# A change to a kernel

A Trainium2 kernel in raw Bass. Each change is traced through the code before it is run; then its result is given, and at the end why.

## The inputs

From the reference program:

~~~python
D_MODEL = 1024
BATCH = 1
SEQ = 128
DEPTH = 2
DEC_BATCH = 1
DEC_SEQ = 512
PAST_LEN = 128
GRID_W = 64
N_MIXERS = 2
N_RET_LAYERS = (DEPTH + 1) // 2
N_MLA_LAYERS = DEPTH // 2
RET_HEADS = 4
RET_DK = D_MODEL // RET_HEADS
RET_DV = 2 * RET_DK
RET_QK_WIDTH = RET_HEADS * RET_DK
RET_V_WIDTH = RET_HEADS * RET_DV
RET_CHUNK = 128
MLA_HEADS = 8
MLA_NOPE = 128
MLA_ROPE = 64
MLA_V = 128
MLA_Q_LORA = 384
MLA_KV_LORA = 256
ROPE_BASE = 10000.0
Q_BLOCK = 128
N_EXPERTS = 16
EC_CAPACITY_FACTOR = 2
EXPERT_FF = 1024
NORM_EPS = 1e-6
kernel_name = "hybrid_retention_mla_ec_diffusion_step"
~~~

The reference program's inputs, by name, type and shape:

~~~text
x_prompt: float32 [1, 128, 1024]
x_sample: float32 [1, 512, 1024]
state_ret_fwd: float32 [1, 1, 4, 256, 512]
state_ret_bwd: float32 [1, 1, 4, 256, 512]
cache_mla_ckv: float32 [1, 1, 128, 256]
cache_mla_krope: float32 [1, 1, 128, 64]
c: float32 [1, 1024]
c_ctx: float32 [1024]
ada_w: float32 [2, 1024, 6144]
ada_b: float32 [2, 6144]
norm_pre: float32 [2, 2, 1024]
norm_post: float32 [2, 2, 1024]
ret_w_in: float32 [1, 1024, 6144]
ret_decay_fwd: float32 [1, 4]
ret_decay_bwd: float32 [1, 4]
ret_w_out: float32 [1, 2048, 1024]
mla_w_in: float32 [1, 1024, 704]
mla_q_norm: float32 [1, 384]
mla_kv_norm: float32 [1, 256]
mla_w_q_b: float32 [1, 384, 1536]
mla_w_kv_b: float32 [1, 256, 2048]
mla_w_out: float32 [1, 1024, 1024]
moe_w_router: float32 [2, 1024, 16]
moe_w_gate: float32 [2, 16, 1024, 1024]
moe_w_up: float32 [2, 16, 1024, 1024]
moe_w_down: float32 [2, 16, 1024, 1024]
~~~

## The kernel

This version passes the check below. Parts that the changes do not touch are left out, as marked.

~~~python
from contextlib import ExitStack
import concourse.bass as bass
# ... lines 3 to 8 stand in the diff
P = 128
D = 1024
KD = D // P
NLAT = 4
NT = 5
LAT = NLAT * P
TOK = NT * P
# ... lines 16 to 18 left out
HALF = 512
SLOT = 4096
HEADS = 4
DK, DV = 256, 512
NE = 16
PAIRS = NE // 2
CAP = 64
CAPP = 16
ROWS = CAP + CAPP
MH = 8
QL, KVL, ROPE = 384, 256, 64
# ... lines 30 to 32 left out
UP, DOWN = 8, 4
PART = UNIT // 2
UNITS = NE * (UP + DOWN)
RAWS, SPLITS = 4, 6
AHEAD = SPLITS - 1
EPS = 1e-6
ATT_SCALE = float((128 + ROPE) ** -0.5)
class Chain:
    def __init__(self, eng, sem):
        self.eng, self.sem, self.base, self.n = eng, sem, 0, 0
    def link(self, ins):
        self.n += 1
        ins.then_inc(self.sem, 1)
        self.eng.wait_ge(self.sem, self.base + self.n)
    def enter(self, i, first, per):
        self.saved, self.per, self.turns_n = self.n, per, 0
        self.base, self.n = (i - first) * per + self.saved, 0
    def leave(self, turns):
        assert self.n == self.per, (self.n, self.per)
        self.base, self.n = 0, self.saved + turns * self.per
def trunk(nc, a, o, STAGE=9):
    ctx = ExitStack()
    with ctx:
        def sb(name, shape, stack=None, dt=F32):
            return (stack or ctx).enter_context(nc.sbuf_tensor(name, shape, dt))
        def sem(name):
            return ctx.enter_context(nc.semaphore(name))
# ... lines 60 to 64 left out
        B1 = sb("B1", [P, NT, D])
        B2 = sb("B2", [P, KD * TOK])
        GATE = sb("GATE", [P, 2, D])
        IDENT = sb("IDENT", [P, P])
        ONES = sb("ONES", [P, P])
        ADA = sb("ADA", [P, DEPTH, 6, KD, 2])
# ... lines 71 to 80 stand in the diff
        with ExitStack() as heads_memory:
            sb("OTHERS", [P, 6 * SLOT + 7552], heads_memory)
            ADA_LO = sb("ADA_LO", [P, 2, HALF], heads_memory, F32R)
        with ExitStack() as mixture_memory:
            RAW_W = sb("RAW_W", [P, RAWS, UNIT], mixture_memory)
            W_HI = sb("W_HI", [P, SPLITS, PART], mixture_memory, F32R)
            W_LO = sb("W_LO", [P, SPLITS, PART], mixture_memory, F32R)
            XET_HI = sb("XET_HI", [P, 2, KD, ROWS], mixture_memory, F32R)
# ... lines 89 to 96 stand in the diff
        HT = B2[:].rearrange("p (k t) -> p k t", k=KD)
        YB2 = B2[:].rearrange("p (t d) -> p t d", t=NT)
        ps = ctx.enter_context(nc.psum_tensor("ps", [P, 8, HALF], F32))
# ... lines 100 to 106 stand in the diff
        NHALF = small(NT)
# ... lines 108 to 114 stand in the diff
        def carve(tensor, width):
            at = [0]
            def take(*shape):
                n = 1
                for s in shape:
                    n *= s
                at[0] += n
                assert at[0] <= width, (at[0], width)
                view = tensor[:, at[0] - n:at[0]]
                if len(shape) == 2:
                    return view.rearrange("p (a b) -> p a b", a=shape[0])
                if len(shape) == 3:
                    return view.rearrange("p (a b c) -> p a b c", a=shape[0], b=shape[1])
                if len(shape) == 4:
                    return view.rearrange("p (a b c e) -> p a b c e", a=shape[0], b=shape[1], c=shape[2])
                return view
            return take
        take = carve(REGION, 8960)
        RAW = take(3, P)
        AROW = take(2, HALF)
        take = carve(REGION, 7552)
        STATE = take(2, HALF)
        QT, KT = take(2, TOK), take(2, TOK)
# ... lines 138 to 143 left out
        take = carve(WLAST, 2 * SLOT)
# ... lines 145 to 151 left out
        take = carve(HEADS_BUF[:], 2 * D)
        QX = take(2, 2, 2, P)
        YN = take(2, HALF)
        DTMP = QX.rearrange("p a b c e -> p (a b c e)")[:, 0:896]
# ... lines 156 to 171 stand in the diff
        KNT = take(2, NK * P)
        QNT = take(2, TOK)
        VP = take(D)
# ... lines 175 to 177 left out
        CKC = take(KVL)
# ... lines 179 to 184 left out
        take = carve(WLAST, 2 * SLOT)
        LATN = take(NT, WIN)
# ... lines 187 to 196 left out
        const_ready = sem("const_ready")
# ... lines 198 to 206 left out
        nt_ss, nt_rstd, nt_xn, nt_tr = sem("nt_ss"), sem("nt_rstd"), sem("nt_xn"), sem("nt_tr")
        nt_evd, nt_eva = sem("nt_evd"), sem("nt_eva")
        gate_diag, gate_mm, gate_ev = sem("gate_diag"), sem("gate_mm"), sem("gate_ev")
# ... lines 210 to 212 left out
        lu_ready, lg_ready, te_ready, dec_ready = sem("lu_ready"), sem("lg_ready"), sem("te_ready"), sem("dec_ready")
# ... lines 214 to 223 left out
        MA = {n: sem("att_" + n) for n in MLAN}
        def act_copy(out, in_, scale=1.0):
            return nc.scalar.activation(out, in_, ACT.Copy, scale=scale)
        NPRE, NPOST, COND, QN, KVN = 0, 32, 64, 80, 83
        COLS = 85
        def norm_col(kind, layer, sub):
            at = (NPRE if kind == "pre" else NPOST) + (layer * 2 + sub) * KD
            return NCOL[:, at:at + KD]
        def scale_col(layer, sub, k, c):
# ... lines 233 to 243 stand in the diff
        def first_part(p, first):
            base, place = first_unit(p, first)
            return 2 * base, 2 * place
        def turn_units(p, first):
            up = lambda e: [(e, w, q) for q in range(4) for w in range(2)]
            down = lambda e: [(e, 2, q) for q in range(4)]
# ... lines 250 to 259 stand in the diff
            return step * h + at
        ada_w = a["ada_w"].rearrange("l (k p) n -> l p k n", p=P)
# ... lines 262 to 273 left out
        def _(sp):
# ... lines 275 to 319 left out
            sp.wait_ge(ada2_used, 40 * HEADS)
            sp.dma_start(X[:, 0:3, :], a["x_sample"][0, 0:3 * P, :].rearrange("(t p) d -> p t d", p=P)).then_inc(x_back, 16)
            sp.wait_ge(yt_mm, NT * HEADS)
            sp.dma_start(X[:, 3, :], a["x_sample"][0, 3 * P:4 * P, :]).then_inc(x_in, 16)
            sp.dma_start(X[:, NLAT, :], a["x_prompt"][0]).then_inc(x_in, 16)
            def mix_load(layer, base, place, i, unit, fresh):
                e, w, q = unit
                if not fresh:
                    sp.wait_ge(MS_["lo"], 2 * (layer * UNITS + base + i - RAWS + 1))
# ... lines 329 to 341 stand in the diff
                    mix_turn(layer, p, False)
                for q in range(4):
                    mix_load(layer, 24 * PAIRS - 4, 20, q, (NE - 1, 2, q), False)
            def mla_loads():
                sp.wait_ge(MS_["lo"], 2 * UNITS)
# ... lines 347 to 375 left out
            for t in range(NT):
                sp.wait_ge(x_ready, NT * (n_x - 1) + t + 1)
                dst = o["y_sample"][0, t * P:(t + 1) * P, :] if t < NLAT else o["y_prompt"][0]
# ... lines 379 to 381 left out
        def _(pool):
            chain = Chain(pool, pool_chain)
            chain.link(nc.gpsimd.memset(IDENT[:], 0.0))
            nc.gpsimd.affine_select(out=IDENT[:], in_=IDENT[:], compare_op=ALU.not_equal, fill=1.0,
                                    base=0, pattern=[[-1, P]], channel_multiplier=1).then_inc(const_ready, 1)
            nc.gpsimd.memset(ONES[:], 1.0).then_inc(const_ready, 1)
# ... lines 388 to 394 stand in the diff
            pool.wait_ge(ada_mm, ADA_FIRST)
            nc.gpsimd.iota(DIFF, [[1, 896]], base=-384, channel_multiplier=-1, **kw).then_inc(const_ready, 1)
# ... lines 397 to 426 left out
            def mix_pool(layer):
                pool.wait_ge(MS_["lg_mm"], layer + 1)
# ... lines 429 to 434 stand in the diff
                        norm_rstd(2, t - 2)
            if STAGE >= 2:
# ... lines 437 to 448 left out
        def _(act):
# ... lines 450 to 503 left out
            def ret_head(h, first, last):
# ... lines 505 to 540 left out
                for j in range(4):
# ... lines 542 to 546 left out
                    dst = o[("state_fwd", "state_bwd")[j // 2]].rearrange("a b h (m p) e -> (a b h) m p e", p=P)
# ... lines 548 to 558 left out
            for j in range(4):
                act.wait_ge(st_out[j], 16 * HEADS)
            def mix_act(layer):
# ... lines 562 to 568 stand in the diff
                    for i in range(lo, hi):
                        unit = (place + i) // 2
                        act.wait_ge(raw_in[unit % RAWS], 16 * (UNITS // RAWS * layer + unit // RAWS + 1) + 2 * (base - place))
                        if place + i >= SPLITS:
                            act.wait_ge(MS_["used"], b["used"] + base + i - SPLITS + 1)
                        at = i % 2 * PART
                        act_copy(W_HI[:, (place + i) % SPLITS], RAW_W[:, unit % RAWS, at:at + PART]).then_inc(MS_["hi"], 1)
                def sil(e, done):
                    act.wait_ge(MS_["used"], b["used"] + done)
                    nc.scalar.activation(HID[0:ROWS, :].rearrange("p (a n) -> p a n", a=2), ps[0:ROWS, 0:2, :], ACT.Silu).then_inc(MS_["sil"], 1)
                def hidden(e, done):
                    act.wait_ge(MS_["used"], b["used"] + done)
# ... lines 581 to 604 stand in the diff
                    base, place = first_part(p, first)
                    up_a, down_b, up_b, down_a = turn_parts(first)
                    at = AHEAD
                    def split_until(done):
# ... lines 609 to 614 stand in the diff
                        split_until(up_a + 2)
                        split_tokens(p + 1, 0, base + up_a)
# ... lines 617 to 625 stand in the diff
                        split_until(up_b + 2)
# ... lines 627 to 641 stand in the diff
                    if not layer:
                        norm_squares(n + 1, t - 2, x_ready, NT * n + t - 1)
                act.wait_ge(x_ready, NT * (n + 1))
            def mla_act():
# ... lines 646 to 654 left out
                for kt in range(NK):
                    act.wait_ge(MA["kv_tr"], kt + 1)
                    for c in range(2):
                        dst, src = KVT[:, c, kt * P:(kt + 1) * P], ps[:, 6 + kt % 2, c * P:(c + 1) * P]
# ... lines 659 to 718 left out
        def _(dve):
# ... lines 720 to 753 left out
                return V_.tensor_tensor(g, g, norm_col("post", layer, sub).unsqueeze(2).to_broadcast([P, KD, 2]), ALU.mult)
# ... lines 755 to 881 left out
            def mix_dve(layer):
# ... lines 883 to 886 left out
                dve.wait_ge(MS_["lgt"], b["lgt"] + 1)
                chain.link(V_.tensor_reduce(MX, logits, AX, ALU.max))
                V_.tensor_tensor(LGS, logits, MX.unsqueeze(2).to_broadcast([P, NT, NE]), ALU.subtract).then_inc(MS_["lgs"], 1)
                dve.wait_ge(MS_["ex"], b["ex"] + 1)
                chain.link(V_.tensor_reduce(RC, LGS, AX, ALU.add))
                chain.link(V_.reciprocal(RC, RC))
                V_.tensor_tensor(AFF, LGS, RC.unsqueeze(2).to_broadcast([P, NT, NE]), ALU.mult).then_inc(MS_["aff"], 1)
# ... lines 894 to 913 stand in the diff
                        slot, at = (place + i) % SPLITS, i % 2 * PART
                        V_.tensor_tensor(W_LO[:, slot], RAW_W[:, (place + i) // 2 % RAWS, at:at + PART],
                                         W_HI[:, slot].bitcast(F32), ALU.subtract).then_inc(MS_["lo"], 1)
                def rest_of(out, src, hi):
                    return V_.tensor_tensor(out, src, hi.bitcast(F32), ALU.subtract)
                def hidden_lo(e):
                    for half in range(2):
# ... lines 921 to 957 stand in the diff
                    V_.tensor_tensor(hid, hid, ps[0:ROWS, 2:4, :], ALU.mult).then_inc(MS_["h"], 1)
                def accumulate(pair, tiles):
                    for t in tiles:
                        for half in range(2):
# ... lines 962 to 973 stand in the diff
                dve.wait_ge(MS_["zero"], b["zero"] + 1)
                def turn(p, first, last):
                    base, place = first_part(p, first)
                    up_a, down_b, up_b, down_a = turn_parts(first)
                    at = AHEAD
                    def split_until(done):
# ... lines 980 to 993 stand in the diff
                        split_until(up_a + 3)
                        split_tokens(p + 1, 0)
# ... lines 996 to 1004 stand in the diff
                    split_until(up_b)
                    hidden(2 * p + 1)
                    if not last:
                        split_until(up_b + 3)
# ... lines 1009 to 1026 stand in the diff
                    if not layer:
                        normalise(n + 1, t - 2)
                dve.wait_ge(x_ready, NT * (n + 1))
# ... lines 1030 to 1103 left out
        def _(pe):
            T = nc.tensor
            def mm(out, lhsT, rhs, first, last):
                return T.matmul(out, lhsT, rhs, start=first, stop=last)
            def tr(out, in_, n=P):
                return T.transpose(out, in_, IDENT[0:n, 0:n])
# ... lines 1110 to 1263 left out
            pe.wait_ge(st_ev, 4 * HEADS)
            def mix_pe(layer):
                b = {n: layer * v for n, v in per_layer.items()}
                pe.wait_ge(wr_in, 16 * (layer + 1))
                for k in range(KD):
                    mm(ps[0:NE, 0, :], WR[:, k, :], HT[:, k, 0:LAT], k == 0, k == KD - 1)
                for k in range(KD):
                    last = mm(ps[0:NE, 1, 0:P], WR[:, k, :], HT[:, k, LAT:TOK], k == 0, k == KD - 1)
# ... lines 1272 to 1297 stand in the diff
                    for i, (x, w) in enumerate(((0, W_HI), (0, W_LO), (1, W_HI))):
                        for half in range(2):
                            last = mm(ps[0:ROWS, out + half, :], tokens[x][:, k, :], w[:, slot, half * HALF:(half + 1) * HALF],
                                      k == 0 and i == 0, k == KD - 1 and i == 2)
                    last.then_inc(MS_["used"], 1)
                def up(n, place, par, lo, hi):
                    tokens = (XET_HI[:, par], XET_LO[:, par])
                    for i in range(lo, hi):
                        part(n + i, place + i, 2 * (i // 2 % 2), tokens, i // 4 * 2 + i % 2)
# ... lines 1307 to 1309 left out
                def hidden_tr(e):
                    pe.wait_ge(MS_["h"], b["h"] + e + 1)
                    for c in range(KD):
# ... lines 1313 to 1376 stand in the diff
                    pe.wait_ge(MS_["t_lo"], b["t_lo"] + 4 * p + 2)
                    if not first:
                        pe.wait_ge(MS_["y_lo"], b["y_lo"] + 2 * p)
                    down(base + up_b, place + up_b, 0, 4)
                    if not first:
                        pe.wait_ge(MS_["c_ev"], b["c_ev"] + 10 * p)
# ... lines 1383 to 1387 left out
                turn(PAIRS - 1, False, True)
                base, place = first_part(PAIRS, False)
# ... lines 1390 to 1396 stand in the diff
                combine(PAIRS - 1, range(NT))
            def mla_pe():
# ... lines 1399 to 1536 left out
    grid, half = 64, ROPE // 2
# ... lines 1538 to 1561 left out
~~~

## The check

Each version is built for the chip and then run in the instruction-level simulator with its race detector on. The run must end, and the outputs must be finite and agree with the reference within bounds. A version can fail by a data race, a semaphore race, a deadlock, NaN or inf, wrong values, a read of memory that it has not written, or a refusal by the build. The simulator fills memory that was never written with NaN and refuses most reads of bytes that still belong to an earlier tile.

## Change 1, to the kernel above

~~~diff
--- before.py
+++ after.py
@@ -3,6 +3,7 @@
 from concourse import mybir
 F32 = mybir.dt.float32
 F32R = mybir.dt.float32r
+U32 = mybir.dt.uint32
 ALU = mybir.AluOpType
 ACT = mybir.ActivationFunctionType
 AX = mybir.AxisListType.X
@@ -71,10 +72,12 @@
         NCOL = sb("NCOL", [P, 88])
         BCOL = sb("BCOL", [P, DEPTH, 48])
         CS = sb("CS", [P, 2, NLAT, ROPE])
-        SLOTNO = sb("SLOTNO", [P, CAP])
         STEP1 = sb("STEP1", [P, LAT])
+        WR = sb("WR", [P, KD, NE])
+        IDX = sb("IDX", [P, ROWS], dt=U32)
+        ROWI = sb("ROWI", [P, PAIRS], dt=U32)
         COND_HL = sb("COND_HL", [P, KD, 4], dt=F32R)
-        SMALL = sb("SMALL", [P, 144])
+        SMALL = sb("SMALL", [P, 145])
         with ExitStack() as mixer_memory:
             W = sb("W", [P, 6, SLOT], mixer_memory)
             REGION = sb("REGION", [P, 8960], mixer_memory)
@@ -89,8 +92,7 @@
             XET_LO = sb("XET_LO", [P, 2, KD, ROWS], mixture_memory, F32R)
             HTE_HI = sb("HTE_HI", [P, KD, ROWS], mixture_memory, F32R)
             HTE_LO = sb("HTE_LO", [P, KD, ROWS], mixture_memory, F32R)
-            CT_HI = sb("CT_HI", [P, NT, P], mixture_memory, F32R)
-            CT_LO = sb("CT_LO", [P, NT, P], mixture_memory, F32R)
+            CT = sb("CT", [P, NT, P], mixture_memory, F32R)
             YE_HI = sb("YE_HI", [P, 2, D], mixture_memory, F32R)
             YE_LO = sb("YE_LO", [P, 2, D], mixture_memory, F32R)
             MIXREG = sb("MIXREG", [P, 3 * TOK], mixture_memory)
@@ -100,7 +102,7 @@
         small_at = [0]
         def small(n):
             small_at[0] += n
-            assert small_at[0] <= 144
+            assert small_at[0] <= 145
             return SMALL[:, small_at[0] - n:small_at[0]]
         SSN, MSN, RSTDN = small(NT), small(NT), small(NT)
         SSU, MSU, RSTDU = small(NT), small(NT), small(NT)
@@ -108,7 +110,7 @@
         LG = small(8)
         NLGB, LGB513 = small(4), small(4)
         LU, LV, LW = small(8), small(8), small(8)
-        TPOS = small(2)
+        TPOS = small(3)
         KDEC = small(2)
         BST, MV, RV, RSY = small(6), small(2 * NT), small(NT), small(NT)
         EPSC, IDLE = small(1), small(1)
@@ -156,16 +158,22 @@
         HID = MIXREG[:, 0:D]
         take = carve(GATE[:].rearrange("p c d -> p (c d)"), 2 * D)
         XET = take(2, KD, ROWS)
-        OH = take(NT, 2, CAP)
-        take = carve(STEP1, LAT)
-        WR = take(KD, NE)
+        OHP = take(NE, CAPP)
         AFF = take(NT, NE)
-        POST = take(NT, NE)
         LGS = take(NT, NE)
         MX = take(NT)
         RC = take(NT)
-        M8 = take(8)
-        WK, SEL, POS = (MIXREG[:, i * TOK:(i + 1) * TOK] for i in range(3))
+        RG = take(2, PAIRS)
+        PRG = take(2, PAIRS)
+        take = carve(MIXREG[:], 3 * TOK)
+        WK, LT = take(TOK), take(TOK)
+        PICK = take(2, ROWS)
+        PM = take(NE, CAPP)
+        take = carve(B1[:].rearrange("p t d -> p (t d)"), NLAT * D)
+        XG = take(D)
+        take(D)
+        XETP = take(KD, NE, CAPP)
+        xn_rows = nc.dram_tensor("xn_rows", [LAT, D], F32).ap()
         take = carve(REGION, 8960)
         KVT = take(2, NK * P)
         KRT = take(NK * P)
@@ -233,11 +241,11 @@
             return ADA[:, layer, 3 * sub + 1, k, c:c + 1]
         def shift_col(layer, sub, k, c):
             return ADA[:, layer, 3 * sub, k, c:c + 1]
-        MIXN = ("lg_mm", "lt_ev", "lgt", "lgs", "ex", "aff", "afft", "pos_tr", "post", "oh", "ohg",
-                "hi", "lo", "used", "xh", "xl", "t_lo", "y_lo", "ct_lo", "sil", "h", "t_mm", "t_ev", "y_ev",
-                "ct_mm", "ct_ev", "c_mm", "c_ev", "x_mm", "xt_ev", "zero")
+        MIXN = ("lg_mm", "lt_ev", "lgt", "lgs", "ex", "aff", "afft", "pick", "pick_tr", "rows", "ohp", "xp_mm", "xp_ev",
+                "hi", "lo", "used", "xh", "xl", "t_lo", "y_lo", "sil", "h", "t_mm", "t_ev", "y_ev",
+                "xg_tr", "xt_ev", "xtp", "ct", "c_mm", "c_ev", "zero")
         MS_ = {n: sem("mix_" + n) for n in MIXN}
-        wr_in = sem("wr_in")
+        wr_in, xn_out, xg_in = sem("wr_in"), sem("xn_out"), sem("xg_in")
         raw_in = [sem(f"raw_in{s}") for s in range(RAWS)]
         def first_unit(p, first):
             return (0, 0) if first else (24 * p - 4, 20)
@@ -250,10 +258,9 @@
             return up(0) + up(1) + down(0) if first else up(2 * p) + down(2 * p - 1) + up(2 * p + 1) + down(2 * p)
         def turn_parts(first):
             return (2 * UP, 2 * UP, 4 * UP, 4 * UP + 2 * DOWN) if first else (2 * UP, 2 * UP + 2 * DOWN, 4 * UP + 2 * DOWN, 4 * UP + 4 * DOWN)
-        per_layer = dict(lg_mm=1, lt_ev=1, lgt=1, lgs=1, ex=1, aff=1, afft=1, pos_tr=1, post=1, oh=PAIRS, ohg=PAIRS,
-                         hi=2 * UNITS, lo=2 * UNITS, used=2 * UNITS, xh=2 * PAIRS, xl=2 * PAIRS, t_lo=2 * NE, y_lo=NE, ct_lo=2 * PAIRS, sil=NE, h=NE, t_mm=2 * NE,
-                         t_ev=2 * NE, y_ev=NE, ct_mm=2 * PAIRS, ct_ev=2 * PAIRS, c_mm=10 * PAIRS,
-                         c_ev=10 * PAIRS, x_mm=3 * PAIRS, xt_ev=3 * PAIRS, zero=1)
+        per_layer = dict(lg_mm=1, lt_ev=1, lgt=1, lgs=1, ex=1, aff=1, afft=1, pick=2, pick_tr=2, rows=1, ohp=1, xp_mm=2, xp_ev=2,
+                         hi=2 * UNITS, lo=2 * UNITS, used=2 * UNITS, xh=2 * PAIRS, xl=2 * PAIRS, t_lo=2 * NE, y_lo=NE, sil=NE, h=NE, t_mm=2 * NE,
+                         t_ev=2 * NE, y_ev=NE, xg_tr=PAIRS, xt_ev=PAIRS, xtp=PAIRS, ct=PAIRS, c_mm=10 * PAIRS, c_ev=10 * PAIRS, zero=1)
         ADA_TILES = [(0, 2, 4), (0, 2, 5), (1, 3, 0), (1, 3, 1), (1, 3, 2)]
         def ada2_chunk(h, t):
             _, step, at = ADA_TILES[t]
@@ -329,13 +336,20 @@
                 src = a[("moe_w_gate", "moe_w_up", "moe_w_down")[w]][layer].rearrange("e (q k p) n -> e q p k n", p=P, k=2)
                 slot = (place + i) % RAWS
                 sp.dma_start(RAW_W[:, slot].rearrange("p (k n) -> p k n", k=2), src[bass.ds(e, 1)][0, q]).then_inc(raw_in[slot], 16)
+            def store_rows(layer):
+                for t in range(NLAT):
+                    sp.wait_ge(nt_xn, NT * (2 * layer + 1) + t + 1)
+                    sp.dma_start(xn_rows[t * P:(t + 1) * P, :], B1[:, t, :]).then_inc(xn_out, 16)
             def mix_turn(layer, p, first):
                 base, place = first_unit(p, first)
                 for i, unit in enumerate(turn_units(p, first)):
+                    if first and i == RAWS:
+                        store_rows(layer)
                     mix_load(layer, base, place, i, unit, first and i < RAWS)
             def mix_all(layer):
-                sp.wait_ge(*((MS_["lg_mm"], layer) if layer else (dec_ready, 5 * HEADS)))
-                sp.dma_start(WR, a["moe_w_router"][layer].rearrange("(k p) e -> p k e", p=P)).then_inc(wr_in, 16)
+                if layer:
+                    sp.wait_ge(MS_["lg_mm"], layer)
+                sp.dma_start(WR[:], a["moe_w_router"][layer].rearrange("(k p) e -> p k e", p=P)).then_inc(wr_in, 16)
                 sp.wait_ge(*((MA["mo_mm"], 2 * NT) if layer else (v_mm, NT * HEADS)))
                 mix_turn(layer, 0, True)
                 with sp.Fori(1, PAIRS) as p:
@@ -388,7 +402,7 @@
             nc.gpsimd.memset(EPSC, EPS).then_inc(const_ready, 1)
             nc.gpsimd.memset(NHALF, -0.5).then_inc(const_ready, 1)
             kw = dict(allow_small_or_imprecise_dtypes=True)
-            nc.gpsimd.iota(SLOTNO[:], [[1, CAP]], base=1, channel_multiplier=0, **kw).then_inc(const_ready, 1)
+            nc.gpsimd.iota(TPOS[:, 2:3], [[1, 1]], base=1, channel_multiplier=1, **kw).then_inc(const_ready, 1)
             nc.gpsimd.iota(STEP1[:], [[1, LAT]], base=1, channel_multiplier=0, **kw).then_inc(const_ready, 1)
             nc.gpsimd.iota(TPOS[:, 0:1], [[1, 1]], base=P - 1, channel_multiplier=-1, **kw).then_inc(const_ready, 1)
             nc.gpsimd.iota(TPOS[:, 1:2], [[1, 1]], base=0, channel_multiplier=1, **kw).then_inc(const_ready, 1)
@@ -429,6 +443,36 @@
                 nc.gpsimd.memset(YB2, 0.0)
                 nc.gpsimd.memset(YE_HI[:, 1].bitcast(F32), 0.0)
                 nc.gpsimd.memset(YE_LO[:, 1].bitcast(F32), 0.0).then_inc(MS_["zero"], 1)
+                b = {n: layer * v for n, v in per_layer.items()}
+                def fetch_rows(pair):
+                    if pair:
+                        pool.wait_ge(MS_["xg_tr"], b["xg_tr"] + pair)
+                    nc.gpsimd.indirect_dma_start(out=XG, out_offset=None, in_=xn_rows,
+                                                 in_offset=bass.IndirectOffsetOnAxis(ap=ROWI[:, pair:pair + 1], axis=0)).then_inc(xg_in, 16)
+                def prompt_columns(pair):
+                    if pair:
+                        pool.wait_ge(MS_["xl"], b["xl"] + 2 * pair)
+                    for e in range(2):
+                        last = nc.gpsimd.tensor_copy(XET[:, e, :, CAP:ROWS], XETP[:, :, 2 * pair + e, :])
+                    last.then_inc(MS_["xtp"], 1)
+                def combine_rows(pair):
+                    if pair:
+                        pool.wait_ge(MS_["c_mm"], b["c_mm"] + 10 * pair)
+                    nc.gpsimd.tensor_scalar(CT[:, 0:NLAT, :].rearrange("p t n -> p (t n)"), STEP1[:], RG[:, 0, pair:pair + 1], None, ALU.is_equal)
+                    nc.gpsimd.tensor_scalar(CT[:, NLAT, :], STEP1[:, 0:P], PRG[:, 0, pair:pair + 1], None, ALU.is_equal).then_inc(MS_["ct"], 1)
+                pool.wait_ge(MS_["rows"], b["rows"] + 1)
+                pool.wait_ge(xn_out, 16 * NLAT * (layer + 1))
+                fetch_rows(0)
+                pool.wait_ge(MS_["xp_ev"], b["xp_ev"] + 2)
+                prompt_columns(0)
+                fetch_rows(1)
+                prompt_columns(1)
+                for pair in range(PAIRS):
+                    if pair + 2 < PAIRS:
+                        fetch_rows(pair + 2)
+                    combine_rows(pair)
+                    if pair + 2 < PAIRS:
+                        prompt_columns(pair + 2)
                 for t in range(NT + 2):
                     update_rstd(2 * layer + 1, t)
                     if not layer:
@@ -562,7 +606,7 @@
                 b = {n: layer * v for n, v in per_layer.items()}
                 norm_act(2 * layer + 1, layer, 1)
                 act.wait_ge(MS_["lg_mm"], b["lg_mm"] + 1)
-                act_copy(SEL[0:NE], ps[0:NE, 0:2, :].rearrange("p a n -> p (a n)")[:, 0:TOK]).then_inc(MS_["lt_ev"], 1)
+                act_copy(LT[0:NE], ps[0:NE, 0:2, :].rearrange("p a n -> p (a n)")[:, 0:TOK]).then_inc(MS_["lt_ev"], 1)
                 act.wait_ge(MS_["lgs"], b["lgs"] + 1)
                 nc.scalar.activation(LGS, LGS, ACT.Exp).then_inc(MS_["ex"], 1)
                 def split_hi(base, place, lo, hi):
@@ -581,24 +625,35 @@
                     for half in range(2):
                         act.wait_ge(MS_["t_mm"], b["t_mm"] + 2 * e + half + 1)
                         act_copy(HTE_HI[:, 4 * half:4 * half + 4, :], ps[:, 6 + half, 0:4 * ROWS].rearrange("p (c r) -> p c r", c=4)).then_inc(MS_["t_ev"], 1)
-                def expert_out(odd, done):
+                def expert_out(pair, odd, done):
                     act.wait_ge(MS_["used"], b["used"] + done)
                     at = 64 * odd
-                    act_copy(YE_HI[at:at + CAP, 0, :].rearrange("p (a n) -> p a n", a=2), ps[0:CAP, 4:6, :])
-                    act_copy(YE_HI[at:at + CAPP, 1, :].rearrange("p (a n) -> p a n", a=2), ps[CAP:ROWS, 4:6, :]).then_inc(MS_["y_ev"], 1)
+                    act_copy(YE_HI[at:at + CAP, 0, :].rearrange("p (a n) -> p a n", a=2), ps[0:CAP, 4:6, :], RG[at:at + CAP, 1, bass.ds(pair, 1)])
+                    act_copy(YE_HI[at:at + CAPP, 1, :].rearrange("p (a n) -> p a n", a=2), ps[CAP:ROWS, 4:6, :],
+                             PRG[at:at + CAPP, 1, bass.ds(pair, 1)]).then_inc(MS_["y_ev"], 1)
+                def modulated(pair):
+                    act.wait_ge(MS_["xg_tr"], b["xg_tr"] + pair + 1)
+                    act.wait_ge(MS_["xl"], b["xl"] + 2 * pair)
+                    for k in range(KD):
+                        src = ps[:, 6 + k // 4, k % 4 * P:(k % 4 + 1) * P].rearrange("p (e r) -> p e r", e=2)
+                        last = nc.scalar.activation(XET[:, :, k, 0:CAP], src, ACT.Identity, scale=scale_col(layer, 1, k, 0), bias=shift_col(layer, 1, k, 0))
+                    last.then_inc(MS_["xt_ev"], 1)
+                def prompt_modulated():
+                    act.wait_ge(MS_["xp_mm"], b["xp_mm"] + 2)
+                    act.wait_ge(xn_out, 16 * NLAT * (layer + 1))
+                    for k in range(4, KD):
+                        src = ps[:, k // 2 - 2, k % 2 * 256:(k % 2 + 1) * 256].rearrange("p (e r) -> p e r", e=NE)
+                        last = nc.scalar.activation(XETP[:, k], src, ACT.Identity, scale=scale_col(layer, 1, k, 1), bias=shift_col(layer, 1, k, 1))
+                    last.then_inc(MS_["xp_ev"], 1)
                 def split_tokens(pair, odd, done):
-                    act.wait_ge(MS_["xt_ev"], b["xt_ev"] + 3 * (pair + 1))
+                    act.wait_ge(MS_["xt_ev"], b["xt_ev"] + pair + 1)
+                    act.wait_ge(MS_["xtp"], b["xtp"] + pair + 1)
                     if done is not None:
                         act.wait_ge(MS_["used"], b["used"] + done)
                     act_copy(XET_HI[:, odd], XET[:, odd]).then_inc(MS_["xh"], 1)
-                def combine_rows(pair):
-                    for half in range(2):
-                        act.wait_ge(MS_["ct_mm"], b["ct_mm"] + 2 * pair + half + 1)
-                        if half == 0:
-                            act_copy(CT_HI[:, 0:4, :], ps[:, 6, :].rearrange("p (t n) -> p t n", t=4)).then_inc(MS_["ct_ev"], 1)
-                        else:
-                            act_copy(CT_HI[:, 4, :], ps[:, 7, 0:P]).then_inc(MS_["ct_ev"], 1)
                 split_hi(0, 0, 0, AHEAD)
+                prompt_modulated()
+                modulated(0)
                 split_tokens(0, 0, None)
                 split_tokens(0, 1, None)
                 def turn(p, first, last):
@@ -609,6 +664,9 @@
                         nonlocal at
                         split_hi(base, place, at, done + AHEAD)
                         at = done + AHEAD
+                    if not last:
+                        split_until(6)
+                        modulated(p + 1)
                     split_until(up_a)
                     sil(2 * p, base + up_a)
                     if not last:
@@ -617,9 +675,7 @@
                     split_until(down_b + 4 * first)
                     hidden(2 * p, base + down_b)
                     if not first:
-                        expert_out(1, base + down_b)
-                        split_until(down_b + 5)
-                        combine_rows(p - 1)
+                        expert_out(p - 1, 1, base + down_b)
                     split_until(up_b)
                     sil(2 * p + 1, base + up_b)
                     if not last:
@@ -627,15 +683,14 @@
                         split_tokens(p + 1, 1, base + up_b)
                     split_until(down_a)
                     hidden(2 * p + 1, base + down_a)
-                    expert_out(0, base + down_a)
+                    expert_out(p, 0, base + down_a)
                 turn(0, True, False)
                 with act.Fori(1, PAIRS - 1) as p:
                     turn(p, False, False)
                 turn(PAIRS - 1, False, True)
                 split_hi(*first_part(PAIRS, False), AHEAD, 2 * DOWN)
-                combine_rows(PAIRS - 1)
                 gates_act(2 * layer + 1)
-                expert_out(1, 2 * UNITS)
+                expert_out(PAIRS - 1, 1, 2 * UNITS)
                 n = 2 * layer + 1
                 for t in range(NT + 2):
                     update_squares(n, t, YB2, B1[:, t % NT, :], MS_["c_ev"], b["c_ev"] + 10 * (PAIRS - 1) + 2 * (t + 1))
@@ -894,20 +949,27 @@
                 dve.wait_ge(MS_["afft"], b["afft"] + 1)
                 V_.tensor_copy(WK[0:NE, 0:LAT], ps[0:NE, 1, :])
                 chain.link(V_.tensor_copy(WK[0:NE, LAT:TOK], ps[0:NE, 2, 0:P]))
-                for lo, hi, cap in ((0, LAT, CAP), (LAT, TOK, CAPP)):
-                    for _ in range(cap // 8):
-                        chain.link(V_.max(M8[0:NE], WK[0:NE, lo:hi]))
-                        chain.link(V_.match_replace(WK[0:NE, lo:hi], M8[0:NE], WK[0:NE, lo:hi], -1.0))
-                chain.link(V_.tensor_scalar(SEL[0:NE], WK[0:NE], 0.0, None, ALU.is_lt))
-                V_.tensor_tensor_scan(POS[0:NE, 0:LAT], SEL[0:NE, 0:LAT], SEL[0:NE, 0:LAT], 0.0, ALU.add, ALU.max)
-                chain.link(V_.tensor_tensor_scan(POS[0:NE, LAT:TOK], SEL[0:NE, LAT:TOK], SEL[0:NE, LAT:TOK], 0.0, ALU.add, ALU.max))
-                V_.tensor_tensor(POS[0:NE], POS[0:NE], SEL[0:NE], ALU.mult).then_inc(MS_["aff"], 1)
-                dve.wait_ge(MS_["pos_tr"], b["pos_tr"] + 1)
-                V_.tensor_copy(POST, ps[:, 3, 0:NT * NE].rearrange("p (t e) -> p t e", t=NT)).then_inc(MS_["post"], 1)
-                dve.wait_ge(MS_["post"], b["post"] + 1)
-                def one_hot(out, pair):
-                    return V_.tensor_tensor(out, SLOTNO[:].unsqueeze(1).unsqueeze(1).to_broadcast([P, NT, 2, CAP]),
-                                            POST[:, :, bass.ds(2 * pair, 2)].unsqueeze(3).to_broadcast([P, NT, 2, CAP]), ALU.is_equal)
+                V_.memset(PRG, 0.0)
+                for lo, hi, cap, at in ((0, LAT, CAP, 0), (LAT, TOK, CAPP, CAP)):
+                    for r in range(at, at + cap, 8):
+                        best = PICK[0:NE, 1, r:r + 8]
+                        chain.link(V_.max(best, WK[0:NE, lo:hi]))
+                        V_.max_index(IDX[0:NE, r:r + 8], best, WK[0:NE, lo:hi])
+                        chain.link(V_.match_replace(WK[0:NE, lo:hi], best, WK[0:NE, lo:hi], -1.0))
+                V_.tensor_scalar(PICK[0:NE, 0, :], IDX[0:NE], 1.0, None, ALU.add).then_inc(MS_["pick"], 1)
+                dve.wait_ge(MS_["pick"], b["pick"] + 1)
+                V_.tensor_tensor(PM[0:NE], IDENT[0:NE, 0:NE].unsqueeze(2).to_broadcast([NE, NE, CAPP]),
+                                 PICK[0:NE, 0, CAP:ROWS].unsqueeze(1).to_broadcast([NE, NE, CAPP]), ALU.mult).then_inc(MS_["pick"], 1)
+                dve.wait_ge(MS_["pick_tr"], b["pick_tr"] + 1)
+                for odd in range(2):
+                    at = 64 * odd
+                    of = lambda lo, hi: ps[lo:hi, 3, 0:2 * NE].rearrange("p (w q o) -> p w q o", w=2, o=2)[:, :, :, odd]
+                    V_.tensor_copy(PRG[at:at + CAPP], of(CAP, ROWS))
+                    last = V_.tensor_copy(RG[at:at + CAP], of(0, CAP))
+                chain.link(last)
+                V_.tensor_scalar(ROWI[:], RG[:, 0, :], -1.0, None, ALU.add).then_inc(MS_["rows"], 1)
+                dve.wait_ge(MS_["pick_tr"], b["pick_tr"] + 2)
+                V_.tensor_scalar(OHP.rearrange("p e r -> p (e r)"), ps[:, 2, 0:NE * CAPP], TPOS[:, 2:3], None, ALU.is_equal).then_inc(MS_["ohp"], 1)
                 def split_lo(base, place, lo, hi):
                     for i in range(lo, hi):
                         dve.wait_ge(MS_["hi"], b["hi"] + base + i + 1)
@@ -921,37 +983,25 @@
                         dve.wait_ge(MS_["t_ev"], b["t_ev"] + 2 * e + half + 1)
                         rest_of(HTE_LO[:, 4 * half:4 * half + 4, :], ps[:, 6 + half, 0:4 * ROWS].rearrange("p (c r) -> p c r", c=4),
                                 HTE_HI[:, 4 * half:4 * half + 4, :]).then_inc(MS_["t_lo"], 1)
-                def expert_out_lo(e, odd):
-                    dve.wait_ge(MS_["y_ev"], b["y_ev"] + e + 1)
+                def expert_out_lo(pair, odd):
+                    dve.wait_ge(MS_["y_ev"], b["y_ev"] + 2 * pair + odd + 1)
                     at = 64 * odd
                     v = lambda y: y.rearrange("p (a n) -> p a n", a=2)
-                    rest_of(v(YE_LO[at:at + CAP, 0, :]), ps[0:CAP, 4:6, :], v(YE_HI[at:at + CAP, 0, :]))
-                    rest_of(v(YE_LO[at:at + CAPP, 1, :]), ps[CAP:ROWS, 4:6, :], v(YE_HI[at:at + CAPP, 1, :])).then_inc(MS_["y_lo"], 1)
-                def combine_lo(pair):
-                    dve.wait_ge(MS_["ct_ev"], b["ct_ev"] + 2 * (pair + 1))
-                    rest_of(CT_LO[:, 0:4, :], ps[:, 6, :].rearrange("p (t n) -> p t n", t=4), CT_HI[:, 0:4, :]).then_inc(MS_["ct_lo"], 1)
-                    rest_of(CT_LO[:, 4, :], ps[:, 7, 0:P], CT_HI[:, 4, :]).then_inc(MS_["ct_lo"], 1)
+                    for lo, hi, u, gates in ((0, CAP, 0, RG), (CAP, ROWS, 1, PRG)):
+                        to = slice(at, at + hi - lo)
+                        last = V_.scalar_tensor_tensor(v(YE_LO[to, u, :]), ps[lo:hi, 4:6, :], gates[to, 1, bass.ds(pair, 1)],
+                                                       v(YE_HI[to, u, :].bitcast(F32)), ALU.mult, ALU.subtract)
+                    last.then_inc(MS_["y_lo"], 1)
                 def split_tokens(pair, odd):
                     dve.wait_ge(MS_["xh"], b["xh"] + 2 * pair + odd + 1)
                     rest_of(XET_LO[:, odd], XET[:, odd], XET_HI[:, odd]).then_inc(MS_["xl"], 1)
-                def gather_rows(pair):
-                    one_hot(OH, pair).then_inc(MS_["oh"], 1)
-                def gated_rows(pair):
-                    chain.link(one_hot(OH, pair))
-                    V_.tensor_tensor(OH, OH, AFF[:, :, bass.ds(2 * pair, 2)].unsqueeze(3).to_broadcast([P, NT, 2, CAP]),
-                                     ALU.mult).then_inc(MS_["ohg"], 1)
-                def modulated(pair, step):
-                    dve.wait_ge(MS_["x_mm"], b["x_mm"] + 3 * pair + step + 1)
-                    u = step // 2
-                    for k in ((0, 1, 2, 3), (4, 5, 6, 7), range(KD))[step]:
-                        if u == 0:
-                            src = ps[:, 6 + k // 4, k % 4 * P:(k % 4 + 1) * P].rearrange("p (e r) -> p e r", e=2)
-                            dst = XET[:, :, k, 0:CAP]
-                        else:
-                            src = ps[:, 6, 2 * CAPP * k:2 * CAPP * (k + 1)].rearrange("p (e r) -> p e r", e=2)
-                            dst = XET[:, :, k, CAP:ROWS]
-                        last = V_.tensor_scalar(dst, src, scale_col(layer, 1, k, u), shift_col(layer, 1, k, u), ALU.mult, ALU.add)
-                    last.then_inc(MS_["xt_ev"], 1)
+                def prompt_modulated():
+                    dve.wait_ge(MS_["xp_mm"], b["xp_mm"] + 1)
+                    dve.wait_ge(xn_out, 16 * NLAT * (layer + 1))
+                    for k in range(4):
+                        src = ps[:, 4 + k // 2, k % 2 * 256:(k % 2 + 1) * 256].rearrange("p (e r) -> p e r", e=NE)
+                        last = V_.tensor_scalar(XETP[:, k], src, scale_col(layer, 1, k, 1), shift_col(layer, 1, k, 1), ALU.mult, ALU.add)
+                    last.then_inc(MS_["xp_ev"], 1)
                 def hidden(e):
                     dve.wait_ge(MS_["sil"], b["sil"] + e + 1)
                     hid = HID[0:ROWS, :].rearrange("p (a n) -> p a n", a=2)
@@ -962,12 +1012,9 @@
                             dve.wait_ge(MS_["c_mm"], b["c_mm"] + 10 * pair + 2 * t + half + 1)
                             dst = YB2[:, t, half * HALF:(half + 1) * HALF]
                             V_.tensor_tensor(dst, ps[:, 6 + half, :], dst, ALU.add).then_inc(MS_["c_ev"], 1)
-                gather_rows(0)
                 split_lo(0, 0, 0, 2)
-                for step in range(3):
-                    modulated(0, step)
-                    if step < 2:
-                        split_lo(0, 0, 2 + step, 3 + step)
+                prompt_modulated()
+                split_lo(0, 0, 2, 4)
                 split_tokens(0, 0)
                 split_lo(0, 0, 4, AHEAD)
                 split_tokens(0, 1)
@@ -980,14 +1027,6 @@
                         nonlocal at
                         split_lo(base, place, at, done + AHEAD)
                         at = done + AHEAD
-                    if not last:
-                        gather_rows(p + 1)
-                        for step in range(3):
-                            split_until(4 * step + 5)
-                            modulated(p + 1, step)
-                    if not first:
-                        split_until(up_a - 2)
-                        gated_rows(p - 1)
                     split_until(up_a)
                     hidden(2 * p)
                     if not last:
@@ -996,9 +1035,7 @@
                     split_until(down_b + 4 * first)
                     hidden_lo(2 * p)
                     if not first:
-                        expert_out_lo(2 * p - 1, 1)
-                        split_until(down_b + 5)
-                        combine_lo(p - 1)
+                        expert_out_lo(p - 1, 1)
                         for t in range(NT):
                             split_until(min(down_b + 9 + 2 * t, up_b))
                             accumulate(p - 1, (t,))
@@ -1009,18 +1046,14 @@
                         split_tokens(p + 1, 1)
                     split_until(down_a)
                     hidden_lo(2 * p + 1)
-                    expert_out_lo(2 * p, 0)
+                    expert_out_lo(p, 0)
                 turn(0, True, False)
                 with dve.Fori(1, PAIRS - 1) as p:
-                    chain.enter(p, 1, 1)
                     turn(p, False, False)
-                chain.leave(PAIRS - 2)
                 turn(PAIRS - 1, False, True)
-                gated_rows(PAIRS - 1)
                 split_lo(*first_part(PAIRS, False), AHEAD, 2 * DOWN)
-                combine_lo(PAIRS - 1)
                 gates_dve(n, layer, 1, HID.rearrange("p (j n) -> p j n", j=2))
-                expert_out_lo(NE - 1, 1)
+                expert_out_lo(PAIRS - 1, 1)
                 accumulate(PAIRS - 1, range(NT))
                 for t in range(NT + 2):
                     update(n, t, YB2)
@@ -1272,26 +1305,28 @@
                 last.then_inc(MS_["lg_mm"], 1)
                 pe.wait_ge(MS_["lt_ev"], b["lt_ev"] + 1)
                 for t in range(NT):
-                    last = tr(ps[:, 3, t * NE:(t + 1) * NE], SEL[0:NE, t * P:(t + 1) * P], NE)
+                    last = tr(ps[:, 3, t * NE:(t + 1) * NE], LT[0:NE, t * P:(t + 1) * P], NE)
                 last.then_inc(MS_["lgt"], 1)
                 pe.wait_ge(MS_["aff"], 2 * b["aff"] + 1)
                 for t in range(NT):
                     last = tr(ps[0:NE, 1 + t // 4, (t % 4) * P:(t % 4 + 1) * P], AFF[:, t, :])
                 last.then_inc(MS_["afft"], 1)
-                pe.wait_ge(MS_["aff"], 2 * b["aff"] + 2)
-                for t in range(NT):
-                    last = tr(ps[:, 3, t * NE:(t + 1) * NE], POS[0:NE, t * P:(t + 1) * P], NE)
-                last.then_inc(MS_["pos_tr"], 1)
-                def gather(pair, step):
-                    for k in ((0, 1, 2, 3), (4, 5, 6, 7), range(KD))[step]:
-                        if step < 2:
-                            for t in range(NLAT):
-                                last = mm(ps[:, 6 + k // 4, k % 4 * P:(k % 4 + 1) * P], B1[:, t, k * P:(k + 1) * P],
-                                          OH[:, t].rearrange("p e r -> p (e r)"), t == 0, t == NLAT - 1)
-                        else:
-                            last = mm(ps[:, 6, 2 * CAPP * k:2 * CAPP * (k + 1)], B1[:, NLAT, k * P:(k + 1) * P],
-                                      OH[:, NLAT, :, 0:CAPP], True, True)
-                    last.then_inc(MS_["x_mm"], 1)
+                pe.wait_ge(MS_["pick"], b["pick"] + 1)
+                for w in range(2):
+                    last = tr(ps[0:ROWS, 3, w * NE:(w + 1) * NE], PICK[0:NE, w, :], NE)
+                last.then_inc(MS_["pick_tr"], 1)
+                pe.wait_ge(MS_["pick"], b["pick"] + 2)
+                mm(ps[:, 2, 0:NE * CAPP], ONES[0:NE, :], PM[0:NE].rearrange("p e r -> p (e r)"), True, True).then_inc(MS_["pick_tr"], 1)
+                def prompt_rows(ks):
+                    for k in ks:
+                        bank = 4 + k // 2 if k < 4 else k // 2 - 2
+                        last = mm(ps[:, bank, k % 2 * 256:(k % 2 + 1) * 256], B1[:, NLAT, k * P:(k + 1) * P], OHP.rearrange("p e r -> p (e r)"), True, True)
+                    last.then_inc(MS_["xp_mm"], 1)
+                def gather(pair):
+                    pe.wait_ge(xg_in, 16 * PAIRS * layer + 16 + 16 * pair)
+                    for k in range(KD):
+                        last = tr(ps[:, 6 + k // 4, k % 4 * P:(k % 4 + 1) * P], XG[:, k * P:(k + 1) * P])
+                    last.then_inc(MS_["xg_tr"], 1)
                 def part(n, place, out, tokens, k):
                     pe.wait_ge(MS_["lo"], b["lo"] + n + 1)
                     slot = place % SPLITS
@@ -1313,64 +1348,52 @@
                         last = tr(ps[:, 6 + c // 4, (c % 4) * ROWS:(c % 4 + 1) * ROWS], HID[0:ROWS, c * P:(c + 1) * P], ROWS)
                         if c % 4 == 3:
                             last.then_inc(MS_["t_mm"], 1)
-                def combine_tr(pair):
-                    pe.wait_ge(MS_["ohg"], b["ohg"] + pair + 1)
-                    for t in range(NT):
-                        last = tr(ps[:, 6 + t // 4, (t % 4) * P:(t % 4 + 1) * P], OH[:, t].rearrange("p e r -> p (e r)"))
-                        if t >= 3:
-                            last.then_inc(MS_["ct_mm"], 1)
                 def combine(pair, tiles):
                     if tiles[0] == 0:
-                        pe.wait_ge(MS_["ct_lo"], b["ct_lo"] + 2 * (pair + 1))
+                        pe.wait_ge(MS_["ct"], b["ct"] + pair + 1)
                         pe.wait_ge(MS_["y_lo"], b["y_lo"] + 2 * (pair + 1))
                     for t in tiles:
                         for half in range(2):
                             if t >= 1:
                                 pe.wait_ge(MS_["c_ev"], b["c_ev"] + 10 * pair + 2 * t + half - 1)
-                            for i, (c, y) in enumerate(((CT_HI, YE_HI), (CT_HI, YE_LO), (CT_LO, YE_HI))):
-                                last = mm(ps[:, 6 + half, :], c[:, t, :], y[:, t // NLAT, half * HALF:(half + 1) * HALF], i == 0, i == 2)
+                            for i, y in enumerate((YE_HI, YE_LO)):
+                                last = mm(ps[:, 6 + half, :], CT[:, t, :], y[:, t // NLAT, half * HALF:(half + 1) * HALF], i == 0, i == 1)
                             last.then_inc(MS_["c_mm"], 1)
-                pe.wait_ge(MS_["oh"], b["oh"] + 1)
-                gather(0, 0)
-                gather(0, 1)
-                pe.wait_ge(MS_["xt_ev"], b["xt_ev"] + 1)
-                gather(0, 2)
+                pe.wait_ge(MS_["ohp"], b["ohp"] + 1)
+                prompt_rows(range(0, 4))
+                prompt_rows(range(4, KD))
+                gather(0)
+                pe.wait_ge(MS_["xp_ev"], b["xp_ev"] + 2)
                 def turn(p, first, last):
                     base, place = first_part(p, first)
                     up_a, down_b, up_b, down_a = turn_parts(first)
                     if not first:
                         pe.wait_ge(MS_["h"], b["h"] + 2 * p)
                     pe.wait_ge(MS_["xl"], b["xl"] + 2 * p + 1)
-                    for step in range(4):
-                        up(base, place, 0, 4 * step, 4 * step + 4)
-                        if not last and step < 3:
-                            if step == 0:
-                                pe.wait_ge(MS_["oh"], b["oh"] + p + 2)
-                                if not first:
-                                    pe.wait_ge(MS_["t_lo"], b["t_lo"] + 4 * p)
-                            if step == 2:
-                                pe.wait_ge(MS_["xt_ev"], b["xt_ev"] + 3 * (p + 1) + 1)
-                            gather(p + 1, step)
+                    up(base, place, 0, 0, 4)
+                    if not last:
+                        if not first:
+                            pe.wait_ge(MS_["t_lo"], b["t_lo"] + 4 * p)
+                        gather(p + 1)
+                    up(base, place, 0, 4, 2 * UP)
                     if not first:
                         pe.wait_ge(MS_["t_lo"], b["t_lo"] + 4 * p)
                         pe.wait_ge(MS_["y_lo"], b["y_lo"] + 2 * p - 1)
                         down(base + up_a, place + up_a, 0, 4)
                         if not last:
-                            pe.wait_ge(MS_["xt_ev"], b["xt_ev"] + 3 * (p + 2))
+                            pe.wait_ge(MS_["xt_ev"], b["xt_ev"] + p + 2)
                         hidden_tr(2 * p)
                         down(base + up_a, place + up_a, 4, 2 * DOWN)
                     pe.wait_ge(MS_["h"], b["h"] + 2 * p + 1)
                     pe.wait_ge(MS_["xl"], b["xl"] + 2 * p + 2)
                     up(base + down_b, place + down_b, 1, 0, 4)
                     if first:
-                        pe.wait_ge(MS_["xt_ev"], b["xt_ev"] + 3 * (p + 2))
+                        pe.wait_ge(MS_["xt_ev"], b["xt_ev"] + p + 2)
                         hidden_tr(2 * p)
                         up(base + down_b, place + down_b, 1, 4, 16)
                     else:
                         pe.wait_ge(MS_["t_lo"], b["t_lo"] + 4 * p + 2)
-                        up(base + down_b, place + down_b, 1, 4, 5)
-                        combine_tr(p - 1)
-                        up(base + down_b, place + down_b, 1, 5, 8)
+                        up(base + down_b, place + down_b, 1, 4, 8)
                         for t in range(NT):
                             combine(p - 1, (t,))
                             up(base + down_b, place + down_b, 1, 8 + 2 * t, min(10 + 2 * t, 2 * UP))
@@ -1390,7 +1413,6 @@
                 pe.wait_ge(MS_["t_lo"], b["t_lo"] + 2 * NE)
                 pe.wait_ge(MS_["y_lo"], b["y_lo"] + NE - 1)
                 down(base, place, 0, 4)
-                combine_tr(PAIRS - 1)
                 for j in range(4):
                     down(base, place, 4 + j, 5 + j)
                     gates_pe(2 * layer + 1, HID.rearrange("p (j n) -> p j n", j=2), (j,))
~~~

### Trace

1. Hunks in order.
- U32 is added. SLOTNO is removed; WR, IDX and ROWI become SBUF tensors; SMALL grows to 145.
- CT_HI and CT_LO become one CT. TPOS gains a column.
- The GATE overlay now holds XET, OHP, AFF, LGS, MX, RC, RG, PRG. MIXREG holds WK, LT, PICK, PM. The B1 overlay holds XG and XETP. DRAM `xn_rows` is new.
- The semaphore list and `per_layer` change: `pick`, `pick_tr`, `rows`, `ohp`, `xp_*`, `xg_tr`, `xtp`, `ct` are new; `pos_tr`, `post`, `oh*`, `ct_*`, `x_mm` go.
- SP stores normalised rows and loads layer 0's WR without the `dec_ready` wait. Pool makes the TPOS iota, row fetches, prompt columns and CT.
- ACT takes `modulated`, half of `prompt_modulated` and the scaled `expert_out`. DVE takes the new selection, PRG/RG, OHP and the gated `expert_out_lo`.
- PE takes PICK transposes in bank 3, the broadcast in bank 2, prompt rows in banks 0, 1, 4, 5 and the gather transposes in banks 6 and 7. `combine` drops CT_LO.

2. Overlay widths. GATE is 2048 wide: 1280 + 256 + 80 + 80 + 5 + 5 + 16 + 16 = 1738. MIXREG is 1920 wide: 640 + 640 + 160 + 256 = 1696. B1's carve is 4096: 1024 + 1024 + 2048 = 4096. SMALL adds one column and its limit rises by one. All fit. CT loses one 640-float tensor and SLOTNO 64 floats, which covers WR (128), IDX (80) and ROWI (8).

3. Selection. `V_.max(best, ...)` is linked, `max_index` reads WK, and `match_replace` is linked afterwards. Could `match_replace` overwrite WK under `max_index`? The Trainium skill describes the next op starting after the pipeline empties (VectorE page), and ScalarE/VectorE queues as FIFO (PSUM page), so the earlier read likely precedes, though no wait orders the two. The last link also covers IDX before the `tensor_scalar` into PICK. `IDX` becomes index plus 1; ROWI subtracts the 1 again after `chain.link(last)`.

4. Are RG and PRG fully written? RG takes partitions 0..63 and 64..127 from bank 3, rows 0..63. PRG takes 0..15 and 64..79 from rows 64..79, and `V_.memset(PRG, 0.0)` supplies the rest, so STEP1, which starts at 1, never matches there. The uninitialised-read suspicion ends here.

5. Prompt rows. OHP compares bank 2 (index + 1) with TPOS column 2 (partition + 1). PE writes k = 0..3 to banks 4, 5 and k = 4..7 to banks 0, 1; DVE waits `xp_mm` 1 and ACT `xp_mm` 2. The XETP writes into B1 tiles 2 and 3 wait for `xn_out` 64, so the stores have left those bytes. PE waits `xp_ev` 2 before the first `up` writes banks 0 to 3.

6. Gather pacing. Pool fetches pair 0 after `rows` and `xn_out`; pair 1 after `xg_tr` 1. In turn 0 PE transposes pair 1 into banks 6, 7 after `xl` 1, which implies `xt_ev` 1, so bank contents of pair 0 are consumed. Turn 3: pool's fetch(4) waits `xg_tr` 4, given by gather(3) in turn 2; PE waits `t_lo` 12 before gather(4). Turn 7 gathers nothing. Pool pair 1 waits `c_mm` 10, produced in turn 1, and `prompt_columns(3)` waits `xl` 6, also turn 1, needing `xtp` 3 from the iteration before. No cycle among these.

7. Removed block in DVE. The old selection ended with `V_.tensor_tensor(POS[0:NE], POS[0:NE], SEL[0:NE], ALU.mult).then_inc(MS_["aff"], 1)`. The other increment is `V_.tensor_tensor(AFF, LGS, RC..., ALU.mult).then_inc(MS_["aff"], 1)`. So `aff` rose by 2 per layer, although `per_layer` says `aff=1`; the waits compensated with `2 * b["aff"] + 1` and `+ 2`. The diff removes the second increment together with the `+ 2` wait. Does the first wait still fit?

8. PE still has `pe.wait_ge(MS_["aff"], 2 * b["aff"] + 1)`, a context line. Layer 0: `b["aff"]` = 0, target 1, and DVE brings it to 1; met. Layer 1: `b["aff"]` = 1 * 1 = 1, target 3. DVE has given 1 in layer 0 and gives 1 in layer 1, total 2. Could DVE raise it again? After the layer 1 AFF it executes `dve.wait_ge(MS_["afft"], b["afft"] + 1)`, target 2, and PE increments `afft` only after the `aff` wait. PE waits for 3 with 2 present; DVE waits for `afft` 2 with 1 present. The new selection increments `pick`, not `aff`. Nothing printed closes the gap. DEPTH is 2, so layer 1 is run, and both queues stop there.

9. GATE overlay at the end of a layer. RG and PRG occupy 1706..1737, inside GATE[:, 1, 682:714]. ACT now runs `gates_act(2 * layer + 1)` and then `expert_out(PAIRS - 1, 1, ...)`, which reads RG and PRG; DVE does likewise with `gates_dve` and `expert_out_lo`. Formerly the last reads of this overlay, `gated_rows` and `combine_tr`, came before the gates. If the gate eviction fills GATE, expert 15's gates are overwritten, and pool's `combine_rows(7)` read is unordered with that write, since PE waits `ct` 8 only in the last `combine`. The bodies of the gate helpers are left out, so this remains a strong suspicion, not a count.

10. Other operands. `scalar_tensor_tensor` takes one PSUM tensor and one SBUF tensor, with scalar and YE_HI starting in the same quadrant, within the Trainium skill's VectorE and PSUM rules. Pool touches only SBUF for CT and XET. No build refusal follows from the printed lines.

11. Weighing. The `aff` count fails on every schedule and is shown entirely by printed lines: layer 1 waits for 3 and only 2 can arrive. The GATE overlap could announce a race at the end of layer 0, or wrong values that the stopped run never gets to compare, but it depends on omitted lines. The forecast is a hang in the second mixture layer.

Verdict before the run: it deadlocks (chance of passing: 3 in 100).

### Result

The version failed with a data race.

~~~text
RaceCondition: Single-core race (core 0)
WRITE(GATE) without proper synchronization with prior op READ(GATE) which is Pool instruction #127, but this WRITE is only synchronized with Pool instructions through #126.
Prior Instruction I-1161 :  PL TensorScalarPtr wait:S[mix_c_mm]>=70 out=[dt.float32r@CT_set:[[640, 128], [1, 512]]] in=[dt.float32@STEP1_set:[[512, 128], [1, 512]], dt.float32@GATE_set+1713:[[2048, 128], [1, 1]]] op0=AluOpType.is_equal reverse0=False op1=AluOpType.bypass reverse1=False apply_transpose=False is_tensor_scalar_addr=False is_scalar_tensor_tensor=False is_tensor_tensor_scan=False negate_second_output=False 
Current Instruction I-3002 : ACT Activation wait:S[gate_mm]>=8 out=[dt.float32@GATE_set+1536:[[2048, 128], [1, 512]]] in=[dt.float32@ps_set+1536:[[4096, 128], [1, 512]], 0, 1, 0] func=ActivationFunctionType.Copy  update:S[gate_ev]++1
~~~

## Trying a fix

Step 9 found it. I-1161 is the CT write of `combine_rows(7)` (`mix_c_mm` 70); its scalar, GATE+1713, is `RG[:, 0, 7]` at 1706 + 7. I-3002 evicts gates over GATE+1536..2047 with no wait on it. Step 8's `aff` target, 3 against 2, is mended too.

~~~diff
--- before.py
+++ after.py
@@ -75,5 +75,5 @@
         STEP1 = sb("STEP1", [P, LAT])
         WR = sb("WR", [P, KD, NE])
-        IDX = sb("IDX", [P, ROWS], dt=U32)
+        PICKED = sb("PICKED", [P, 4 * PAIRS])
         ROWI = sb("ROWI", [P, PAIRS], dt=U32)
         COND_HL = sb("COND_HL", [P, KD, 4], dt=F32R)
@@ -164,4 +164,5 @@
         MX = take(NT)
         RC = take(NT)
+        take = carve(PICKED[:], 4 * PAIRS)
         RG = take(2, PAIRS)
         PRG = take(2, PAIRS)
@@ -170,4 +171,5 @@
         PICK = take(2, ROWS)
         PM = take(NE, CAPP)
+        IDX = take(ROWS).bitcast(U32)
         take = carve(B1[:].rearrange("p t d -> p (t d)"), NLAT * D)
         XG = take(D)
@@ -1308,5 +1310,5 @@
                     last = tr(ps[:, 3, t * NE:(t + 1) * NE], LT[0:NE, t * P:(t + 1) * P], NE)
                 last.then_inc(MS_["lgt"], 1)
-                pe.wait_ge(MS_["aff"], 2 * b["aff"] + 1)
+                pe.wait_ge(MS_["aff"], b["aff"] + 1)
                 for t in range(NT):
                     last = tr(ps[0:NE, 1 + t // 4, (t % 4) * P:(t % 4 + 1) * P], AFF[:, t, :])
~~~

RG and PRG leave GATE for a tensor of 32 columns that no gate eviction touches, so the last `combine_rows` and `expert_out` read intact values. IDX moves into MIXREG, 1696 + 80 = 1776 of 1920, where POS stood, so SBUF use falls by 48 floats. Layer 1 now waits for `aff` 2, which arrives. The risk is a further fault in layer 1, which the stopped run may not have reached, or a refused bitcast view. Chance of passing: 77 in 100.

The patched version passed the check.

The run confirms that storage for RG and PRG outside GATE, with the corrected `aff` wait, passes through both layers. It tests neither hunk alone, and the patched version was not run on a chip. The patch cures the fault: it adds no wait and keeps the Pool fetches and the gated `expert_out`. It gives up only the sharing of GATE for these 32 columns, which now stay allocated for the whole kernel.

## Why change 1 failed

The rule comes from the message: a write must be ordered after the earlier read of its bytes, and where the two stand on different engines that takes a wait, or a chain of waits. Before the change, ACT's `combine_rows(PAIRS - 1)` waited for `ct_mm` ahead of `gates_act`, so the last readers of the overlay had finished.

ACT has a second fault on the same bytes: in program order its last `expert_out` comes after `gates_act`, so it reads its scales where the gates already stand. A chip would be harmed too, since the engines run independently and that overwritten scale is wrong on any schedule. This rests on I-3002 belonging to `gates_act`, whose body is left out; its engine and its `gate_mm` and `gate_ev` semaphores point to that.

The second rule: a wait's target may not exceed the increments that can arrive before it.

The trace in hindsight. Step 11 ranked wrongly. It put the layer 1 hang first because it is certain and step 9's overlap only a possibility "at the end of layer 0", without weighing that layer 0 comes earlier and that the detector stops the run there.

Step 9 had the right columns, pair and missing order, yet called the write unsettled. The body of the gate helper is left out. Still, `GATE = sb("GATE", [P, 2, D])`, the name `gates_act` and the removed `ct_mm` wait made it very probable.

The hang of steps 7 and 8 is sound by count. The first run stopped before it, and the patched version does not have it, since its wait reads `b["aff"] + 1`.

Step 3 leaned on the pipeline drain and the FIFO queue. The Trainium skill's VectorE page adds that an instruction which is not held can start earlier.

Step 2 balanced the new tensors against `CT`, but `CT` is allocated under `mixture_memory`, while `WR`, `IDX` and `ROWI` were allocated for the whole kernel. The saving therefore does not cover them in the phases that use `heads_memory` or `mixer_memory`. The build accepted the sizes, but that argument does not show it.

To carry over. When a change moves data into a buffer that a later phase refills, list every reader on each engine and find what orders it before the refill, above all where the change removes a wait. When two faults stand, place them by layer and order before ranking by certainty.
